# A change to a kernel

A Trainium2 kernel in Tile. Each change is traced through the code before it is run; then its result is given, and at the end why.

## The inputs

From the reference program:

~~~python
D_MODEL = 1024
BATCH = 1
SEQ = 1024
DEPTH = 2
GRID_W = 64
CTX_LEN = 256
N_MIXERS = 2
NORM_EPS = 1e-6
MLSTM_HEADS = 8
MLSTM_DV = D_MODEL // MLSTM_HEADS
MLSTM_DQK = MLSTM_DV // 2
MLSTM_QK_W = MLSTM_HEADS * MLSTM_DQK
MLSTM_V_W = MLSTM_HEADS * MLSTM_DV
MLSTM_O_W = MLSTM_V_W
MLSTM_GATE_W = 4 * MLSTM_HEADS
MLSTM_IN_W = 2 * MLSTM_QK_W + MLSTM_V_W + MLSTM_O_W + MLSTM_GATE_W
MLSTM_SPLITS = [MLSTM_QK_W, 2 * MLSTM_QK_W, 2 * MLSTM_QK_W + MLSTM_V_W, 2 * MLSTM_QK_W + MLSTM_V_W + MLSTM_O_W]
MLSTM_CHUNK = 64
GATE_SOFTCAP = 15.0
POOL_WINDOWS = (2, 4, 8, 16)
POOL_GROUPS = len(POOL_WINDOWS)
POOL_GW = D_MODEL // POOL_GROUPS
D_FF = 4 * D_MODEL
kernel_name = "hybrid_mlstm_pool_flow_backbone"
_drawn_inputs = setup_inputs
def setup_inputs(seed: int = 0) -> dict:
    key = jax.random.key(seed)
    ks = jax.random.split(key, 18)
    D = D_MODEL
    n_a = (DEPTH + 1) // N_MIXERS
    n_b = DEPTH // N_MIXERS
    def nrm(k, shape, s):
        return jax.random.normal(k, shape, jnp.float32) * s
    f_bias = jnp.linspace(3.0, 6.0, MLSTM_HEADS, dtype=jnp.float32)
    zeros_h = jnp.zeros((MLSTM_HEADS,), jnp.float32)
    gate_base = jnp.stack([zeros_h, f_bias, zeros_h, f_bias])
    return {
        "x": nrm(ks[0], (BATCH, SEQ, D), 1.0),
        "c": nrm(ks[1], (BATCH, D), 1.0),
        "ctx": nrm(ks[2], (BATCH, CTX_LEN, D), 1.0),
        "c_ctx": nrm(ks[3], (D,), 1.0),
        "ada_w": nrm(ks[4], (DEPTH, D, 6 * D), 0.5 * D ** -0.5),
        "ada_b": nrm(ks[5], (DEPTH, 6 * D), 0.02),
        "norm1_g": 1.0 + nrm(ks[6], (DEPTH, D), 0.02),
        "norm2_g": 1.0 + nrm(ks[7], (DEPTH, D), 0.02),
        "mlstm_w_in": nrm(ks[8], (n_a, D, MLSTM_IN_W), D ** -0.5),
        "mlstm_gate_b": gate_base + nrm(ks[9], (n_a, 4, MLSTM_HEADS), 0.1),
        "mlstm_norm_g": 1.0 + nrm(ks[10], (n_a, MLSTM_V_W), 0.02),
        "mlstm_w_out": nrm(ks[11], (n_a, MLSTM_V_W, D), MLSTM_V_W ** -0.5),
        "pool_w": nrm(ks[12], (n_b, POOL_GROUPS, POOL_GW, POOL_GW), POOL_GW ** -0.5),
        "pool_scale": 1.0 + nrm(ks[13], (n_b, D), 0.02),
        "mlp_w1": nrm(ks[14], (DEPTH, D, D_FF), D ** -0.5),
        "mlp_w2": nrm(ks[15], (DEPTH, D_FF, D), D_FF ** -0.5),
        "final_g": 1.0 + nrm(ks[16], (D,), 0.02),
    }
def setup_inputs(seed=0):
    import zlib
    import numpy as np
    out = dict(_drawn_inputs(seed))
    spreads = {}
    factors = {'norm1_g': 5.236,
     'norm2_g': 4.509,
     'mlstm_norm_g': 21.468,
     'pool_scale': 29.276,
     'final_g': 8.11}
    for name, (base, spread) in spreads.items():
        noise = np.random.default_rng([zlib.crc32(name.encode()), seed]).standard_normal(out[name].shape)
        drawn = base * np.exp(spread * noise) if base else spread * noise
        out[name] = __import__('jax').numpy.asarray(drawn.astype(out[name].dtype))
    for name, factor in factors.items():
        out[name] = (out[name] * factor).astype(out[name].dtype)
    return out
~~~

## The kernel

This version passes the check below. Parts that the changes do not touch are left out, as marked.

~~~python
from contextlib import ExitStack
import numpy as np
import concourse.bass as bass
import concourse.tile as tile
from concourse import mybir
from concourse._compat import with_exitstack
F32 = mybir.dt.float32
F32R = mybir.dt.float32r
AF = mybir.ActivationFunctionType
ALU = mybir.AluOpType
AX = mybir.AxisListType
P = 128
D = 1024
T = 1024
NCTX = 256
KT = 8
H = 8
DFF = 4096
NF = 32
EPS = 1e-6
LOW = 500
BP = 12
AH = 500
MA = 0
SH = 2
ST = 40
WA = 1
M0 = 15
F0 = 8
F1 = 4
NCH = 8
NEG = -1e30
WINDOWS = (2, 4, 8, 16)
V_ADAB = 0
V_N1 = 96
V_N2 = 112
V_MG = 128
V_PS = 136
V_FG = 144
V_NUM = 152
C_ID = 0
C_ONE = 128
class Net:
    def __init__(self, ctx, tc, io, dbg=None):
        self.tc = tc
        self.nc = tc.nc
        self.io = io
        self.ctx = ctx
        e = ctx.enter_context
        self.psA = e(tc.tile_pool(name="psA", bufs=1, space=bass.MemoryType.PSUM))
        self.bank = 0
        self.psN = e(tc.tile_pool(name="psN", bufs=2, space=bass.MemoryType.PSUM))
        self.psC = e(tc.tile_pool(name="psC", bufs=1, space=bass.MemoryType.PSUM))
        self.dr = e(tc.tile_pool(name="dr", bufs=1, space=bass.MemoryType.DRAM))
        self.sb = e(tc.tile_pool(name="sb", bufs=1))
        self.gx = ExitStack()
        self.gp = self.gx.enter_context(tc.tile_pool(name="gp", bufs=1))
        self.r = None
    def region(self, name, **bufs):
        if self.r is not None:
            self.rx.close()
        self.rx = ExitStack()
        self.bufs = bufs
        self.r = self.rx.enter_context(self.tc.tile_pool(name=name, bufs=1)) if name else None
    def t(self, shape, tag, bufs=1, dt=F32, name=None):
        return self.r.tile(shape, dt, name=name or tag, tag=tag, bufs=self.bufs.get(tag, bufs))
    def kept(self, shape, name):
        return self.gp.tile(shape, F32, name=name, tag=name, bufs=1)
    def fixed(self, shape, name, dt=F32):
        return self.sb.tile(shape, dt, name=name, tag=name, bufs=1)
    def small(self, shape, name, bufs=4):
        return self.sb.tile(shape, F32, name=name, tag=name, bufs=bufs)
    def op16(self, name):
        return self.sb.tile([P, 2, 512], F32R, name=name, tag="A", bufs=16)
    def tmp(self, shape, name, dt=F32):
        return self.sb.tile(shape, dt, name=name, tag="tmp", bufs=3)
    def tmr(self, shape, name, dt=F32):
        return self.sb.tile(shape, dt, name=name, tag="tmr", bufs=2)
    def raw(self, shape, name):
        return self.sb.tile(shape, F32, name=name, tag="wraw", bufs=2)
    def whl(self, shape, name, lo):
        return self.sb.tile(shape, F32R, name=name, tag="wl" if lo else "wh", bufs=2)
    def pa(self, shape, name="pa", bank=None):
        if bank is None:
            bank = self.bank
            self.bank = (bank + 1) % 3
        return self.psA.tile(shape, F32, name=name, tag=f"pa{bank}")
    def pn(self, name="pn"):
        return self.psN.tile([P, 2, 512], F32, name=name, tag="pn")
    def pc(self, shape, name="pc"):
        return self.psC.tile(shape, F32, name=name, tag="pc")
    def sub(self, src, hi, lo, eng=None):
        (eng or self.nc.vector).tensor_tensor(out=lo, in0=src, in1=hi.bitcast(F32), op=ALU.subtract)
    def split(self, src, hi, lo, eng=None):
        self.nc.scalar.activation(hi, src, AF.Copy)
        self.sub(src, hi, lo, eng)
    def mm3(self, out, lh, ll, rh, rl, start, stop):
        mm = self.nc.tensor.matmul
        mm(out=out, lhsT=lh, rhs=rh, start=start, stop=False)
        mm(out=out, lhsT=lh, rhs=rl, start=False, stop=False)
        mm(out=out, lhsT=ll, rhs=rh, start=False, stop=stop)
    def load_w(self, src, shape, name, eng=None):
        w = self.raw(shape, name)
        self.nc.sync.dma_start(out=w, in_=src)
        hi = self.whl(shape, name + "h", 0)
        lo = self.whl(shape, name + "l", 1)
        self.split(w, hi, lo, eng)
        return hi, lo
    def setup(self):
        nc = self.nc
        self.cst = self.fixed([P, 256], "cst")
        self.tri = self.t([P, 2, P], "tri")
        self.vec = self.fixed([P, V_NUM], "vec")
        self.scc = self.fixed([P, KT, 2], "scc")
        self.gb = self.fixed([P, 32], "gb")
        nc.sync.dma_start(out=self.scc, in_=self.io["cc"])
        nc.sync.dma_start(out=self.cst, in_=self.io["cst"][:, 0:256])
        nc.sync.dma_start(out=self.tri.rearrange("p a b -> p (a b)"), in_=self.io["cst"][:, 256:512])
        nc.sync.dma_start(out=self.vec, in_=self.io["vec"])
        nc.sync.dma_start(out=self.gb, in_=self.io["gb"])
        self.ident = self.cst[:, C_ID:C_ID + P]
        self.ones = self.cst[:, C_ONE:C_ONE + P]
        self.nhalf = self.fixed([P, 8], "nhalf")
        nc.vector.memset(self.nhalf, -0.5)
        e = self.fixed([P, KT, 2], "sce")
        nc.scalar.activation(e, self.scc, AF.Exp, scale=-1.0)
        nc.vector.tensor_scalar(out=e, in0=e, scalar1=1.0, scalar2=None, op0=ALU.add)
        nc.vector.reciprocal(out=e, in_=e)
        nc.vector.tensor_tensor(out=self.scc, in0=self.scc, in1=e, op=ALU.mult)
        self.mod = [self.fixed([P, 48], f"mod{l}") for l in range(2)]
        self.uh = [[[None] * 2 for _ in range(4)] for _ in range(2)]
        self.ul = [[[None] * 2 for _ in range(4)] for _ in range(2)]
        self.gsc = [self.fixed([P, 2, KT], f"gsc{l}") for l in range(2)]
        self.pg = self.fixed([P, KT], "pg")
    def silu_rows(self, parts):
        nc = self.nc
        self.sbc = self.t([P, 256 * len(parts)], "sbc")
        for n, q in enumerate(parts):
            ps = self.pc([P, 2, P])
            for k in range(2):
                dg = self.tmp([P, P], "dgs")
                nc.vector.tensor_scalar(out=dg, in0=self.ident, scalar1=self.scc[:, 2 * q + k, 0:1], scalar2=None, op0=ALU.mult)
                nc.tensor.matmul(out=ps[:, k, :], lhsT=self.ones, rhs=dg, start=True, stop=True)
            nc.scalar.activation(self.sbc[:, 256 * n:256 * n + 256], ps.rearrange("p a b -> p (a b)"), AF.Copy)
    def mod_col(self, l, i, out, q=0):
        nc = self.nc
        n = self.sbc.shape[-1]
        w = self.t([P, n], "ada0", 2)
        (nc.gpsimd if l else nc.sync).dma_start(out=w, in_=self.io["adaT"][48 * l + i - 16, :, 256 * q:256 * q + n])
        nc.vector.scalar_tensor_tensor(out=w, in0=w, scalar=1.0, in1=self.sbc, op0=ALU.mult, op1=ALU.mult, accum_out=out[:, i:i + 1])
    def mod_done(self, l, first):
        nc = self.nc
        s = self.mod[l][:, first:48]
        b = self.vec[:, V_ADAB + 48 * l + first:V_ADAB + 48 * l + 48]
        nc.vector.tensor_tensor(out=s, in0=s, in1=b, op=ALU.add)
        for which in range(2):
            if l == 0 and which == 0:
                continue
            sc = self.mod[l][:, 8:16] if which == 0 else self.mod[l][:, 32:40]
            o = (V_N1 if which == 0 else V_N2) + KT * l
            nc.vector.scalar_tensor_tensor(out=self.gsc[l][:, which, :], in0=sc, scalar=1.0, in1=self.vec[:, o:o + KT],
                                           op0=ALU.add, op1=ALU.mult)
        if l == 1:
            nc.vector.tensor_tensor(out=self.pg, in0=self.mod[1][:, 16:24], in1=self.vec[:, V_PS:V_PS + KT], op=ALU.mult)
    def rinv_bcast(self, ss, chunks, out):
        nc = self.nc
        pc = self.pc([P, 4, 2])
        for c in range(chunks):
            for i, s in enumerate(ss):
                nc.tensor.matmul(out=pc[:, c, :], lhsT=s[:, P * c:P * c + P], rhs=self.ones[:, 0:2], start=i == 0, stop=i == len(ss) - 1)
        r = self.small([P, 4], "rv")[:, 0:chunks]
        nc.vector.tensor_scalar(out=r, in0=pc[:, 0:chunks, 0], scalar1=1.0 / D, scalar2=EPS, op0=ALU.mult, op1=ALU.add)
        nc.gpsimd.tensor_tensor(out=r, in0=r, in1=self.nhalf[:, 0:chunks], op=ALU.pow)
        ps = self.pc([P, 512], "rbp")
        dg = self.tmp([P, chunks, P], "dgr")
        nc.vector.tensor_tensor(out=dg, in0=self.ident.unsqueeze(1).to_broadcast([P, chunks, P]),
                                in1=r.unsqueeze(2).to_broadcast([P, chunks, P]), op=ALU.mult)
        nc.tensor.matmul(out=ps[:, 0:P * chunks], lhsT=self.ones, rhs=dg.rearrange("p a b -> p (a b)"), start=True, stop=True)
        nc.scalar.activation(out, ps[:, 0:P * chunks], AF.Copy)
    def squares(self, tiles, eng=None, apart=0):
        nc = self.nc
        eng = eng or nc.vector
        n = tiles[0].shape[-1]
        acc = self.small([P, 512], "acc", 1)[:, 0:n]
        nc.scalar.activation(acc, tiles[0], AF.Square)
        self.acc = [acc]
        for i, x in enumerate(tiles[1:]):
            s = self.tmp([P, 512], "sq")[:, 0:n]
            nc.scalar.activation(s, x, AF.Square)
            if i + 1 < len(tiles) - apart:
                eng.tensor_tensor(out=acc, in0=acc, in1=s, op=ALU.add)
            else:
                self.acc.append(s)
            yield
    def norm_tile(self, x, gs, rb, sh, hi, lo, eng=None):
        nc = self.nc
        n = x.shape[-1]
        t = self.tmp([P, 512], "nt")[:, 0:n]
        nc.vector.scalar_tensor_tensor(out=t, in0=x, scalar=gs, in1=rb, op0=ALU.mult, op1=ALU.mult)
        nc.scalar.activation(hi, t, AF.Identity, bias=sh)
        nc.vector.scalar_tensor_tensor(out=lo, in0=t, scalar=sh, in1=hi.bitcast(F32), op0=ALU.add, op1=ALU.subtract)
    def ada_load(self, p):
        w = []
        for q in range(4):
            if p < 2:
                if q % 2 == 0:
                    t = self.t([P, KT, 288], ("wvh", "wvl")[q // 2], 2, F32R).bitcast(F32).rearrange("p k n -> p (k n)")
                w.append(t[:, 1024 * (q % 2):1024 * (q % 2) + 1024].rearrange("p (k n) -> p k n", k=2))
            else:
                w.append(self.op16("ada").bitcast(F32))
            self.nc.sync.dma_start(out=w[-1], in_=self.io["adaP"][p, q])
        return w
    def ada_rows(self, p, w, ms, gbias):
        nc = self.nc
        pr = self.pa([P, 512], "pr", 2 * (p % 2))
        for k in range(KT):
            nc.tensor.matmul(out=pr[0:2, :], lhsT=self.scc[:, k, :], rhs=w[k // 2][:, k % 2], start=k == 0, stop=k == KT - 1)
        row = self.tmp([2, 512], "row")
        nc.scalar.activation(row, pr[0:2, :], AF.Copy)
        pt = self.pa([P, 4, 2], "pt", 1)
        for i in range(4):
            nc.tensor.transpose(out=pt[:, i], in_=row[:, P * i:P * i + P], identity=self.cst[0:2, C_ID:C_ID + 2])
        for i in range(2):
            k = 2 * p + i
            nc.vector.tensor_scalar(out=ms[:, k, 0], in0=pt[:, i], scalar1=self.vec[:, V_ADAB + k:V_ADAB + k + 1], scalar2=None, op0=ALU.add)
            nc.vector.tensor_scalar(out=ms[:, k, 1], in0=pt[:, 2 + i], scalar1=self.vec[:, V_N1 + k:V_N1 + k + 1],
                                    scalar2=gbias[:, k:k + 1], op0=ALU.mult, op1=ALU.add)
    def front(self):
        nc = self.nc
        g = nc.gpsimd
        gbias = self.fixed([P, KT], "gbias")
        nc.vector.scalar_tensor_tensor(out=gbias, in0=self.vec[:, V_ADAB + 8:V_ADAB + 16], scalar=1.0,
                                       in1=self.vec[:, V_N1:V_N1 + KT], op0=ALU.add, op1=ALU.mult)
        ms = self.fixed([P, KT, 2, 2], "ms")
        self.x = [[None] * 2 for _ in range(4)]
        rbs = [self.tmr([P, 512], "rbx") for i in range(2)]
        self.xh = [[None] * 2 for _ in range(4)]
        self.xl = [[None] * 2 for _ in range(4)]
        def load(hf):
            for a in range(4):
                x = self.sb.tile([P, 2, 512], F32, name="x", tag="X", bufs=8)
                nc.sync.dma_start(out=x, in_=self.io["xT"][2 * a:2 * a + 2, :, 512 * hf:512 * hf + 512].rearrange("k p t -> p k t"))
                self.x[a][hf] = x
        def stats(hf):
            for _ in self.squares([self.x[k // 2][hf][:, k % 2] for k in range(KT)]):
                pass
            self.rinv_bcast(self.acc, 4, rbs[hf])
        def norm(p, hf):
            xh, xl = self.op16("xnh"), self.op16("xnl")
            for i in range(2):
                k = 2 * p + i
                self.norm_tile(self.x[p][hf][:, i], ms[:, k, 1, 0:1], rbs[hf], ms[:, k, 0, 0:1], xh[:, i], xl[:, i])
            self.xh[p][hf], self.xl[p][hf] = xh, xl
        w = [self.ada_load(0)]
        load(0)
        load(1)
        w.append(self.ada_load(1))
        W = [self.load_w(self.io["wk"][m], [P, KT, P], "wqk") for m in range(2)]
        w += [self.ada_load(p) for p in range(2, 4)]
        cs = []
        for a in range(2):
            c = self.t([P, 4, NCTX], "ada0", 2, name="ctxr")
            nc.sync.dma_start(out=c, in_=self.io["ctxT"][4 * a:4 * a + 4].rearrange("k p t -> p k t"))
            cs.append(c)
        self.ada_rows(0, w[0], ms, gbias)
        stats(0)
        stats(1)
        pk = [self.pn("pk0") for _ in range(2)]
        for p in range(4):
            if p < 3:
                self.ada_rows(p + 1, w[p + 1], ms, gbias)
            for hf in range(2):
                norm(p, hf)
            for m in range(2):
                for hf in range(2):
                    for i in range(2):
                        k = 2 * p + i
                        self.mm3(pk[m][:, hf], W[m][0][:, k], W[m][1][:, k], self.xh[p][hf][:, i], self.xl[p][hf][:, i], k == 0, k == KT - 1)
        self.kqd = self.dr.tile([10, 2, P, 2, 2, P], F32, name="kqd")
        for m in range(2):
            for hf in range(2):
                self.store_qk(pk[m][:, hf], 1, m, hf)
        self.ch = [self.t([P, 4, NCTX], "cnh", 2, F32R) for _ in range(2)]
        self.cl = [self.t([P, 4, NCTX], "cnl", 2, F32R) for _ in range(2)]
        rbc = self.small([P, 512], "rbs", 1)[:, 0:NCTX]
        for _ in self.squares([cs[k // 4][:, k % 4] for k in range(KT)], g):
            pass
        self.rinv_bcast(self.acc, 2, rbc)
        for k in range(KT):
            self.norm_tile(cs[k // 4][:, k % 4], ms[:, k, 1, 1:2], rbc, ms[:, k, 0, 1:2], self.ch[k // 4][:, k % 4], self.cl[k // 4][:, k % 4])
        for m in range(2):
            self.piece(W[m], 2, lambda ps: self.store_qk(ps, 1, m, 2))
    def xn(self, k, c, lo):
        if c < NCH:
            t = (self.xl if lo else self.xh)[k // 2][c // 4]
            return t[:, k % 2, P * (c % 4):P * (c % 4) + P]
        t = (self.cl if lo else self.ch)[k // 4]
        return t[:, k % 4, P * (c - NCH):P * (c - NCH) + P]
    def proj_v(self, side):
        nc = self.nc
        self.vd = self.dr.tile([10, P, H, P], F32, name="vd")
        self.G = self.t([P, 10, 32], "G")
        off = 0
        for g in range(4):
# ... lines 305 to 330 left out
            if g == 0:
                self.gates()
    def piece(self, w, hf, evac, bank=None):
        hi, lo = w
        ps = self.pa([P, NCTX if hf == 2 else 512], "pb", bank)
        for k in range(KT):
            if hf == 2:
                rh, rl = self.ch[k // 4][:, k % 4], self.cl[k // 4][:, k % 4]
            else:
                rh, rl = self.xh[k // 2][hf][:, k % 2], self.xl[k // 2][hf][:, k % 2]
            self.mm3(ps, hi[:, k], lo[:, k], rh, rl, k == 0, k == KT - 1)
        evac(ps)
    def store_qk(self, ps, which, m, hf):
        nc = self.nc
        n = 2 if hf == 2 else 4
        st = self.tmr([P, n, P], "qst")
        nc.scalar.activation(st, ps.rearrange("p (c t) -> p c t", t=P), AF.Copy, scale=1.0 if which else 0.125)
        nc.sync.dma_start(out=self.kqd[4 * hf:4 * hf + n, m // 2, :, which, m % 2].rearrange("c p t -> p c t"), in_=st)
    def proj_qk(self, which, tiles, halves, bank=None):
        for m in tiles:
            w = self.load_w(self.io["wk" if which else "wq"][m], [P, KT, P], "wqk")
            for hf in halves:
                self.piece(w, hf, lambda ps: self.store_qk(ps, which, m, hf), bank)
                yield
    def proj_o(self, hf, bank=None):
        nc = self.nc
        if hf == 0:
            self.od = self.dr.tile([NCH, 2, P, 4, P], F32, name="od")
        for m in range(KT):
            w = self.load_w(self.io["wo"][m], [P, KT, P], "wo")
            def evac(ps):
                t = self.tmr([P, 4, P], "ot")
                nc.scalar.activation(t, ps.rearrange("p (c t) -> p c t", t=P), AF.Sigmoid)
                nc.gpsimd.tensor_scalar(out=t, in0=t, scalar1=self.vec[:, V_MG + m:V_MG + m + 1], scalar2=None, op0=ALU.mult)
                nc.sync.dma_start(out=self.od[4 * hf:4 * hf + 4, m // 4, :, m % 4].rearrange("c p t -> p c t"), in_=t)
            self.piece(w, hf, evac, 1 + m % 2)
            yield
    def gates(self):
# ... lines 369 to 371 left out
        pool = [[self.sb.tile([P, D], F32, name="gt", tag=w, bufs=2), 0] for w in ("wh", "wl")]
        def t(shape):
            n = int(np.prod(shape[1:]))
            s = pool[0] if pool[0][1] + n <= D else pool[1]
            s[1] += n
            ap = s[0][0:shape[0], s[1] - n:s[1]]
            if len(shape) == 3:
                return ap.rearrange("p (a b) -> p a b", b=shape[2])
            if len(shape) == 4:
                return ap.rearrange("p (a b c) -> p a b c", b=shape[2], c=shape[3])
            return ap
        G = self.G
# ... lines 384 to 415 left out
        row = t([P, P])
# ... lines 417 to 462 left out
        self.nmd = self.dr.tile([NCH, 2, 2, 4, P], F32, name="nmd")
        self.wid = self.dr.tile([NCH * 2, 2, 2, 2, P], F32, name="wid")
# ... lines 465 to 468 left out
        pn = self.pc([P, P], "pgn")
# ... lines 470 to 473 left out
    def scan_setup(self):
        nc = self.nc
        self.vs = [self.t([P, 4, 130], f"v{i}") for i in range(4)]
        for t in self.vs:
            nc.gpsimd.memset(t[:, :, P:130], 1.0)
        self.qbd = [self.t([P, 2, 2, P], f"qbd{i}") for i in range(2)]
        self.Cf = [self.t([P, 2, 260], f"cf{i}") for i in range(2)]
        self.Cb = [self.t([P, 2, 260], f"cb{i}") for i in range(6)]
        for t in self.qbd + self.Cf + self.Cb:
            nc.gpsimd.memset(t, 0.0)
        self.nv = 0
        self.cbd = self.dr.tile([NCH, 2, P, 2, 260], F32, name="cbd")
    def values(self, c, i):
        v = self.vs[self.nv % 4]
        self.nv += 1
        self.nc.sync.dma_start(out=v[:, :, 0:P], in_=self.vd[c, :, 4 * i:4 * i + 4])
        return v
    def update(self, c, i, d, k, v, old, new, psum):
        nc = self.nc
        pk = self.pc([P, 2, P], "pk")
        for j in range(2):
            nc.tensor.transpose(out=pk[:, j], in_=k[:, j], identity=self.ident)
        wk = self.t([P, 4, 64], "wk", 2)
        w = self.ws[:, d, c, 4 * i:4 * i + 4].unsqueeze(2).to_broadcast([P, 4, 64])
        nc.vector.tensor_tensor(out=wk, in0=pk.rearrange("p j (a d) -> p (j a) d", a=2), in1=w, op=ALU.mult)
        wk = wk.rearrange("p (j a) d -> p j (a d)", a=2)
        for j in range(2):
            pu = psum(j)
            nc.tensor.matmul(out=pu, lhsT=wk[:, j], rhs=v[:, 2 * j:2 * j + 2].rearrange("p a v -> p (a v)"), start=True, stop=True)
            for a in range(2):
# ... lines 504 to 506 left out
                else:
                    nc.vector.scalar_tensor_tensor(out=new[r, j, cs], in0=old[r, j, cs], scalar=self.al[r, d, c, 2 * i + j:2 * i + j + 1],
                                                   in1=pu[r, cs], op0=ALU.mult, op1=ALU.add)
    def keys(self, c, i):
        k = self.t([P, 2, 2, P], "qk", 2, name="kr")
        self.nc.sync.dma_start(out=k[:, 1], in_=self.kqd[c, i, :, 1])
        return k[:, 1]
    def backward_states(self):
        nc = self.nc
        def psum():
            pn = self.pn("pu")
            return lambda j: pn[:, j, 0:260]
# ... lines 519 to 537 left out
    def unit(self, c, i):
# ... lines 539 to 543 left out
        E = self.t([P, 2, 4, P], "E", 2)
# ... lines 545 to 563 left out
        ps = self.pa([P, 4, P], "psc", 0)
# ... lines 565 to 567 left out
        W = []
# ... lines 569 to 574 left out
        for j in range(2):
# ... lines 576 to 587 left out
            for a in range(2):
# ... lines 589 to 591 left out
                jk = self.tmr([P, P], "jk")
                nc.scalar.activation(jk, hb[:, h], AF.Square, accum_out=ssq[:, h:h + 1])
        if c < NCH - 1:
            self.update(c, i, 0, qk[:, 1], vs, self.Cf[i], self.Cf[i], lambda j: self.pc([P, 260], "pu"))
        v.tensor_scalar(out=ssq, in0=ssq, scalar1=1.0 / P, scalar2=EPS, op0=ALU.mult, op1=ALU.add)
        g.tensor_tensor(out=ssq, in0=ssq, in1=self.nhalf[:, 0:4], op=ALU.pow)
        g.tensor_tensor(out=hb, in0=hb, in1=ssq.unsqueeze(2).to_broadcast([P, 4, P]), op=ALU.mult)
        so = self.t([P, 4, P], "so", 2)
        nc.sync.dma_start(out=so, in_=self.od[c, i])
        if c % 4 == 0 and i == 0:
            self.yh = [self.op16("yh") for _ in range(4)]
            self.yl = [self.op16("yl") for _ in range(4)]
        py = self.pa([P, 4, P], "py", 1)
        for h in range(4):
            nc.tensor.transpose(out=py[:, h], in_=hb[:, h], identity=self.ident)
        y = so
        v.tensor_tensor(out=y, in0=py, in1=so, op=ALU.mult)
        for b in range(2):
            self.split(y[:, 2 * b:2 * b + 2], self.yh[2 * i + b][:, :, o:o + P], self.yl[2 * i + b][:, :, o:o + P])
    def out_proj(self, hf, yh, yl):
        nc = self.nc
        for m in range(KT):
            hi, lo = self.load_w(self.io["wout"][m], [P, KT, P], "wo")
            ps = self.pa([P, 512], "po", 2)
            for k in range(KT):
                self.mm3(ps, hi[:, k], lo[:, k], yh[k // 2][:, k % 2], yl[k // 2][:, k % 2], k == 0, k == KT - 1)
            x = self.x[m // 2][hf][:, m % 2]
            nc.vector.scalar_tensor_tensor(out=x, in0=ps, scalar=self.mod[0][:, 16 + m:17 + m], in1=x, op0=ALU.mult, op1=ALU.add)
            yield
    def rstd(self, hf, eng=None, lo=0, n=512, apart=0):
        rb = self.small([P, 512], "rbs", 1)[:, 0:n]
        yield from self.squares([self.x[k // 2][hf][:, k % 2, lo:lo + n] for k in range(KT)], eng, apart)
        self.rinv_bcast(self.acc, n // P, rb)
        self.rb = rb
        yield
    def norm(self, l, hf, share=False):
        g = self.nc.gpsimd
        yield from self.rstd(hf, g if share == 1 else None)
        rb = self.rb
        for a in range(4):
            uh, ul = self.op16("uh"), self.op16("ul")
            self.uh[l][a][hf], self.ul[l][a][hf] = uh, ul
            for i in range(2):
                k = 2 * a + i
                gs, sh = self.gsc[l][:, 1, k:k + 1], self.mod[l][:, 24 + k:25 + k]
                if share and i:
                    t = self.tmp([P, 512], "nt")
                    g.tensor_tensor(out=t, in0=self.x[a][hf][:, i], in1=rb, op=ALU.mult)
                    self.nc.scalar.activation(t, t, AF.Identity, bias=sh, scale=gs)
                    self.split(t, uh[:, i], ul[:, i])
                else:
                    self.norm_tile(self.x[a][hf][:, i], gs, rb, sh, uh[:, i], ul[:, i])
                yield
    def up(self, l, fb, halves):
        nc = self.nc
        for hf in halves:
            self.hh[hf] = [self.t([P, 2, 512], "h", 8, F32R, "hh") for _ in range(2)]
            self.hl[hf] = [self.t([P, 2, 512], "h", 8, F32R, "hl") for _ in range(2)]
        for i in range(4):
            hi, lo = self.load_w(self.io["w1"][l, 4 * fb + i], [P, KT, P], "w1", self.weng)
            for hf in halves:
                ps = self.pa([P, 512], "pu1")
                for k in range(KT):
                    self.mm3(ps, hi[:, k], lo[:, k], self.uh[l][k // 2][hf][:, k % 2], self.ul[l][k // 2][hf][:, k % 2], k == 0, k == KT - 1)
                r = self.tmr([P, 512], "r")
                nc.scalar.activation(r, ps, AF.Relu)
                nc.vector.scalar_tensor_tensor(out=r, in0=ps, scalar=0.0, in1=r, op0=ALU.max, op1=ALU.mult)
                self.split(r, self.hh[hf][i // 2][:, i % 2], self.hl[hf][i // 2][:, i % 2])
                yield
    def load_down(self, l, fb, i):
        nc = self.nc
        if i == 0:
            self.w2h, self.w2l = [], []
        w = self.raw([P, D], "w2r")
        nc.sync.dma_start(out=w, in_=self.io["w2"][l, 4 * fb + i])
        hi = self.t([P, D], "w2h", 4, F32R)
        lo = self.t([P, D], "w2l", 4, F32R)
        self.split(w, hi, lo, self.weng)
        self.w2h.append(hi)
        self.w2l.append(lo)
    def down(self, l, fb, halves, n=512):
        for i in range(4):
            self.load_down(l, fb, i)
        for hf in halves:
            yield from self.down_part(l, hf, 0, n)
    def down_part(self, l, hf, lo, n):
        nc = self.nc
        for a in range(4):
            pn = self.pa([P, 2, n], "pd") if n == 256 and a % 2 else self.pn()
            for i in range(2):
                m = 2 * a + i
                for f in range(4):
                    self.mm3(pn[:, i, 0:n], self.w2h[f][:, P * m:P * m + P], self.w2l[f][:, P * m:P * m + P],
                             self.hh[hf][f // 2][:, f % 2, lo:lo + n], self.hl[hf][f // 2][:, f % 2, lo:lo + n], f == 0, f == 3)
                x = self.x[a][hf][:, i, lo:lo + n]
                nc.vector.scalar_tensor_tensor(out=x, in0=pn[:, i, 0:n], scalar=self.mod[l][:, 40 + m:41 + m], in1=x, op0=ALU.mult, op1=ALU.add)
            yield
    def block(self, l, fb, halves, n=512):
        yield from self.up(l, fb, halves)
        yield from self.down(l, fb, halves, n)
    def pool(self, hf):
        nc = self.nc
        v = nc.vector
        g = nc.gpsimd
        yield from self.rstd(hf, g)
        rb = self.rb
        for a in range(4):
            inv = self.small([P, 64], "inv", 2)
            nc.sync.dma_start(out=inv, in_=self.io["inv"][:, a])
            if a % 2 == 0:
                pw = self.op16("pw").bitcast(F32).rearrange("p a (b c) -> p a b c", b=2)
                for b in range(2):
                    nc.sync.dma_start(out=pw[:, b], in_=self.io["poolw"][a + b].rearrange("c p d -> p c d"))
            pt = self.op16("pt").bitcast(F32)
            for i in range(2):
# ... lines 707 to 738 left out
    def mixer1(self, hf):
        yield from self.pool(hf)
        yield from self.norm(1, hf, SH)
# ... lines 742 to 759 left out
    def weave(self, main, sides, ahead=0):
        n = 0
        done = [0] * len(sides)
        for _ in main:
            n += 1
            for i, (g, steps, total) in enumerate(sides):
                self.tc.cur_priority -= ahead
                while done[i] < steps * n / total:
                    next(g, None)
                    done[i] += 1
                self.tc.cur_priority += ahead
        for g, _, _ in sides:
            for _ in g:
                pass
    def low(self, gen, n):
        p = self.tc.cur_priority
        self.tc.cur_priority = p + LOW
        for _ in range(n):
            next(gen, None)
        self.tc.cur_priority = p + self.tc.cur_priority - p - LOW
    def chain(self, *gens):
        for g in gens:
            yield from g
    def take(self, gen, n):
        for _ in range(n):
            next(gen, None)
            yield
    def mods0(self):
        self.silu_rows(range(4))
        for i in range(16, 48):
            self.mod_col(0, i, self.mod[0])
            yield
        self.mod_done(0, 16)
    def mods1(self):
        part = self.fixed([P, 48], "modp")
        for q in range(4):
            self.silu_rows((q,))
            for i in range(48):
                self.mod_col(1, i, part if q else self.mod[1], q)
                if i % 2:
                    yield
            if q:
                self.nc.vector.tensor_tensor(out=self.mod[1], in0=self.mod[1], in1=part, op=ALU.add)
        self.mod_done(1, 0)
    def run(self):
        self.weng = None
        self.region("r1")
        self.setup()
        self.front()
        mods = self.mods0()
        self.proj_v(lambda: next(mods, None))
        for _ in mods:
            pass
        for _ in self.proj_qk(1, (2, 3), (0, 1, 2)):
            pass
        self.region("r2")
        self.scan_setup()
        self.weave(self.chain(self.proj_qk(0, range(4), (0,)), self.proj_o(0), self.proj_o(1)), [(self.backward_states(), 20, BP)], AH)
        fill = self.proj_qk(0, range(4), (1,), 2)
        for u in range(16):
            if u == 8:
                self.low(fill, 99)
                fill = self.out_proj(0, self.yh, self.yl)
            self.unit(u // 2, u % 2)
            if u >= 8 or u % 2:
                self.low(fill, 1)
        self.low(fill, 99)
        self.region(None)
        self.gx.close()
        self.region("r3", ada0=3)
        self.weave(self.out_proj(1, self.yh, self.yl), [(self.norm(0, 0), 18, 6)])
        self.hh, self.hl = [None, None], [None, None]
        self.weave(self.up(0, 0, [0]), [(self.norm(0, 1), 18, 4)])
        h0 = self.hh[0], self.hl[0]
        for _ in self.up(0, 0, [1]):
            pass
        for _ in self.down(0, 0, [0, 1]):
# ... lines 837 to 849 left out
        for _ in self.block(1, 7, [0]):
# ... lines 851 to 853 left out
        for _ in self.final(1, 256, 256):
            pass
        self.rx.close()
def host_arrays(x, c, ctx, c_ctx, ada_w, ada_b, norm1_g, norm2_g, mlstm_w_in, mlstm_gate_b,
                mlstm_norm_g, mlstm_w_out, pool_w, pool_scale, mlp_w1, mlp_w2, final_g):
    A = np.ascontiguousarray
    o = {}
    o["xT"] = A(x[0].T).reshape(KT, P, T)
    o["ctxT"] = A(ctx[0].T).reshape(KT, P, NCTX)
    o["cc"] = A(np.stack([c[0].reshape(KT, P), c_ctx.reshape(KT, P)], -1).transpose(1, 0, 2))
    a0 = ada_w[0][:, :2048].reshape(4, 2, P, 2, 4, 2, P)
    o["adaP"] = A(a0.transpose(4, 0, 2, 1, 3, 5, 6)).reshape(4, 4, P, 2, 512)
    at = np.concatenate([ada_w[0][:, 2048:], ada_w[1]], 1)
    o["adaT"] = A(at.T).reshape(80, P, D)
    def cols(t):
        return t.reshape(-1, P).T
    o["vec"] = A(np.concatenate([cols(ada_b[0]), cols(ada_b[1]), cols(norm1_g), cols(norm2_g), cols(mlstm_norm_g),
                                 cols(pool_scale), cols(final_g)], 1))
    s = np.arange(P)
    inv = np.zeros((4, 64), np.float32)
    for i, w in enumerate(WINDOWS):
        t = np.arange(64)
        inv[i] = w / (np.minimum(t - w // 2 + w, 64) - np.maximum(t - w // 2, 0))
    o["cst"] = A(np.concatenate([np.eye(P), np.ones((P, P)), s[:, None] <= s[None, :], s[:, None] >= s[None, :]], 1).astype(np.float32))
    o["inv"] = A(np.broadcast_to(inv, (P, 4, 64)))
    w = mlstm_w_in[0]
    gcol = [3072 + 8 * g + h for g in (0, 2, 1, 3) for h in range(H)]
    o["wv"] = A(np.concatenate([w[:, gcol], w[:, 1024:2048]], 1)).reshape(KT, P, 1056)
    gb = mlstm_gate_b[0][[0, 2, 1, 3]].reshape(1, 32)
    o["gb"] = A(np.broadcast_to(gb, (P, 32)))
    def stat(m):
        return A(m.reshape(KT, P, -1, P).transpose(2, 1, 0, 3))
    o["wq"] = stat(w[:, 0:512])
    o["wk"] = stat(w[:, 512:1024])
    o["wo"] = stat(w[:, 2048:3072])
    o["wout"] = stat(mlstm_w_out[0])
    o["poolw"] = A(pool_w[0].reshape(4, 2, P, 256))
    o["w1"] = np.stack([stat(mlp_w1[l]) for l in range(2)])
    o["w2"] = A(mlp_w2.reshape(2, NF, P, D))
    return o
@with_exitstack
def net_kernel(ctx, tc, io):
    Net(ctx, tc, io).run()
def kernel(**inputs):
# ... lines 898 to 900 left out
    arrays, io = {}, {}
    for name, a in host_arrays(**{k: np.asarray(v) for k, v in inputs.items()}).items():
        arrays[f"in_{name}"] = a
        io[name] = nc.dram_tensor(f"in_{name}", a.shape, mybir.dt.from_np(a.dtype), kind="ExternalInput").ap()
    io["outT"] = nc.dram_tensor("out_T", (KT, P, T), F32, kind="ExternalOutput").ap()
# ... lines 906 to 910 left out
~~~

## The check

Each version is built for the chip and then run in the instruction-level simulator with its race detector on. The run must end, and the outputs must be finite and agree with the reference within bounds. A version can fail by a data race, a semaphore race, a deadlock, NaN or inf, wrong values, a read of memory that it has not written, or a refusal by the build. The simulator fills memory that was never written with NaN and refuses most reads of bytes that still belong to an earlier tile. Tile gives a tile its slot at its first write; tiles of one tag take their slots in the order in which the code first writes them, while other ready work may be reordered; a deadlock over slots is found when the kernel is built.

## Change 1, to the kernel above

~~~diff
--- before.py
+++ after.py
@@ -27,6 +27,12 @@
 WA = 1
 M0 = 15
 F0 = 8
+AP = (1, 3)
+SQ = ()
+RP = (3,)
+WARM = 0
+LD = (4, 0, 6, 7, 1, 5, 2, 3)
+ORD = "S0 R0 S1 R1 N00 N01 K00 K01 R2 N10 N11 K10 K11 R3 C N20 N21 K20 K21 N30 N31 K30 K31"
 F1 = 4
 NCH = 8
 NEG = -1e30
@@ -108,25 +114,31 @@
         return hi, lo
     def setup(self):
         nc = self.nc
-        self.cst = self.fixed([P, 256], "cst")
+        self.cst = self.fixed([P, 258], "cst")
         self.tri = self.t([P, 2, P], "tri")
         self.vec = self.fixed([P, V_NUM], "vec")
         self.scc = self.fixed([P, KT, 2], "scc")
         self.gb = self.fixed([P, 32], "gb")
         nc.sync.dma_start(out=self.scc, in_=self.io["cc"])
-        nc.sync.dma_start(out=self.cst, in_=self.io["cst"][:, 0:256])
-        nc.sync.dma_start(out=self.tri.rearrange("p a b -> p (a b)"), in_=self.io["cst"][:, 256:512])
+        nc.sync.dma_start(out=self.cst, in_=self.io["cst"][:, 0:258])
+        nc.sync.dma_start(out=self.tri.rearrange("p a b -> p (a b)"), in_=self.io["cst"][:, 258:514])
         nc.sync.dma_start(out=self.vec, in_=self.io["vec"])
         nc.sync.dma_start(out=self.gb, in_=self.io["gb"])
         self.ident = self.cst[:, C_ID:C_ID + P]
         self.ones = self.cst[:, C_ONE:C_ONE + P]
         self.nhalf = self.fixed([P, 8], "nhalf")
         nc.vector.memset(self.nhalf, -0.5)
+        z = self.tmr([P, 512], "warm")
+        nc.gpsimd.memset(z, 0.0)
+        for _ in range(WARM):
+            nc.tensor.matmul(out=self.pc([P, 512], "warm"), lhsT=z[:, 0:P], rhs=z, start=True, stop=True)
         e = self.fixed([P, KT, 2], "sce")
         nc.scalar.activation(e, self.scc, AF.Exp, scale=-1.0)
         nc.vector.tensor_scalar(out=e, in0=e, scalar1=1.0, scalar2=None, op0=ALU.add)
         nc.vector.reciprocal(out=e, in_=e)
         nc.vector.tensor_tensor(out=self.scc, in0=self.scc, in1=e, op=ALU.mult)
+        self.sccs = self.fixed([P, KT, 4], "sccs", F32R)
+        self.split(self.scc, self.sccs[:, :, 0:2], self.sccs[:, :, 2:4])
         self.mod = [self.fixed([P, 48], f"mod{l}") for l in range(2)]
         self.uh = [[[None] * 2 for _ in range(4)] for _ in range(2)]
         self.ul = [[[None] * 2 for _ in range(4)] for _ in range(2)]
@@ -145,9 +157,14 @@
     def mod_col(self, l, i, out, q=0):
         nc = self.nc
         n = self.sbc.shape[-1]
-        w = self.t([P, n], "ada0", 2)
-        (nc.gpsimd if l else nc.sync).dma_start(out=w, in_=self.io["adaT"][48 * l + i - 16, :, 256 * q:256 * q + n])
-        nc.vector.scalar_tensor_tensor(out=w, in0=w, scalar=1.0, in1=self.sbc, op0=ALU.mult, op1=ALU.mult, accum_out=out[:, i:i + 1])
+        w = self.tmp([P, n], "adat") if l else self.t([P, n], "ada0", 2)
+        (nc.gpsimd if l else nc.sync).dma_start(out=w, in_=self.io["adaT"][48 * l + i - 16, :, n * q:n * q + n])
+        s = nc.vector.scalar_tensor_tensor(out=w, in0=w, scalar=1.0, in1=self.sbc, op0=ALU.mult, op1=ALU.mult, accum_out=out[:, i:i + 1])
+        if l:
+            self.behind(s)
+    def behind(self, ins):
+        if self.mark is not None:
+            self.tc.add_manual_dep(ins.ins, self.mark.ins.name, mybir.DependencyInfo(mybir.DependencyClass.NoSync, mybir.DependencyReason.DATA))
     def mod_done(self, l, first):
         nc = self.nc
         s = self.mod[l][:, first:48]
@@ -168,6 +185,9 @@
         for c in range(chunks):
             for i, s in enumerate(ss):
                 nc.tensor.matmul(out=pc[:, c, :], lhsT=s[:, P * c:P * c + P], rhs=self.ones[:, 0:2], start=i == 0, stop=i == len(ss) - 1)
+        self.rinv(pc, chunks, out)
+    def rinv(self, pc, chunks, out):
+        nc = self.nc
         r = self.small([P, 4], "rv")[:, 0:chunks]
         nc.vector.tensor_scalar(out=r, in0=pc[:, 0:chunks, 0], scalar1=1.0 / D, scalar2=EPS, op0=ALU.mult, op1=ALU.add)
         nc.gpsimd.tensor_tensor(out=r, in0=r, in1=self.nhalf[:, 0:chunks], op=ALU.pow)
@@ -213,13 +233,26 @@
     def ada_rows(self, p, w, ms, gbias):
         nc = self.nc
         pr = self.pa([P, 512], "pr", 2 * (p % 2))
-        for k in range(KT):
-            nc.tensor.matmul(out=pr[0:2, :], lhsT=self.scc[:, k, :], rhs=w[k // 2][:, k % 2], start=k == 0, stop=k == KT - 1)
-        row = self.tmp([2, 512], "row")
-        nc.scalar.activation(row, pr[0:2, :], AF.Copy)
+        mm = nc.tensor.matmul
+        split = p in RP
+        n = 4 if split else 2
+        for q in range(4):
+            if split:
+                hi = self.t([P, 2, 512], "ada0", 2, F32R, "adah")
+                lo = self.op16("adal")
+                self.split(w[q], hi, lo, nc.gpsimd if q in AP else None)
+            for i in range(2):
+                k = 2 * q + i
+                if split:
+                    mm(out=pr[0:4, :], lhsT=self.sccs[:, k, :], rhs=hi[:, i], start=k == 0, stop=False)
+                    mm(out=pr[0:4, :], lhsT=self.sccs[:, k, :], rhs=lo[:, i], start=False, stop=k == KT - 1)
+                else:
+                    mm(out=pr[0:2, :], lhsT=self.scc[:, k, :], rhs=w[q][:, i], start=k == 0, stop=k == KT - 1)
+        row = self.tmp([n, 512], "row")
+        nc.scalar.activation(row, pr[0:n, :], AF.Copy)
         pt = self.pa([P, 4, 2], "pt", 1)
         for i in range(4):
-            nc.tensor.transpose(out=pt[:, i], in_=row[:, P * i:P * i + P], identity=self.cst[0:2, C_ID:C_ID + 2])
+            nc.tensor.matmul(out=pt[:, i], lhsT=row[:, P * i:P * i + P], rhs=self.cst[0:n, 256:258], start=True, stop=True)
         for i in range(2):
             k = 2 * p + i
             nc.vector.tensor_scalar(out=ms[:, k, 0], in0=pt[:, i], scalar1=self.vec[:, V_ADAB + k:V_ADAB + k + 1], scalar2=None, op0=ALU.add)
@@ -242,7 +275,16 @@
                 nc.sync.dma_start(out=x, in_=self.io["xT"][2 * a:2 * a + 2, :, 512 * hf:512 * hf + 512].rearrange("k p t -> p k t"))
                 self.x[a][hf] = x
         def stats(hf):
-            for _ in self.squares([self.x[k // 2][hf][:, k % 2] for k in range(KT)]):
+            if hf in SQ:
+                pc = self.pc([P, 4, 2])
+                for k in range(KT):
+                    s = self.tmp([P, 512], "sq")
+                    nc.scalar.activation(s, self.x[k // 2][hf][:, k % 2], AF.Square)
+                    for c in range(4):
+                        nc.tensor.matmul(out=pc[:, c, :], lhsT=s[:, P * c:P * c + P], rhs=self.ones[:, 0:2], start=k + c == 0, stop=k + c == KT + 2)
+                self.rinv(pc, 4, rbs[hf])
+                return
+            for _ in self.squares([self.x[k // 2][hf][:, k % 2] for k in range(KT)], None):
                 pass
             self.rinv_bcast(self.acc, 4, rbs[hf])
         def norm(p, hf):
@@ -251,31 +293,29 @@
                 k = 2 * p + i
                 self.norm_tile(self.x[p][hf][:, i], ms[:, k, 1, 0:1], rbs[hf], ms[:, k, 0, 0:1], xh[:, i], xl[:, i])
             self.xh[p][hf], self.xl[p][hf] = xh, xl
-        w = [self.ada_load(0)]
-        load(0)
-        load(1)
-        w.append(self.ada_load(1))
-        W = [self.load_w(self.io["wk"][m], [P, KT, P], "wqk") for m in range(2)]
-        w += [self.ada_load(p) for p in range(2, 4)]
+        w, W = [None] * 4, [None] * 2
+        for s in LD:
+            if s < 4:
+                w[s] = self.ada_load(s)
+            elif s < 6:
+                load(s - 4)
+            else:
+                W[s - 6] = self.load_w(self.io["wk"][s - 6], [P, KT, P], "wqk")
         cs = []
-        for a in range(2):
-            c = self.t([P, 4, NCTX], "ada0", 2, name="ctxr")
-            nc.sync.dma_start(out=c, in_=self.io["ctxT"][4 * a:4 * a + 4].rearrange("k p t -> p k t"))
-            cs.append(c)
-        self.ada_rows(0, w[0], ms, gbias)
-        stats(0)
-        stats(1)
         pk = [self.pn("pk0") for _ in range(2)]
-        for p in range(4):
-            if p < 3:
-                self.ada_rows(p + 1, w[p + 1], ms, gbias)
-            for hf in range(2):
-                norm(p, hf)
+        def keys(p, hf):
             for m in range(2):
-                for hf in range(2):
-                    for i in range(2):
-                        k = 2 * p + i
-                        self.mm3(pk[m][:, hf], W[m][0][:, k], W[m][1][:, k], self.xh[p][hf][:, i], self.xl[p][hf][:, i], k == 0, k == KT - 1)
+                for i in range(2):
+                    k = 2 * p + i
+                    self.mm3(pk[m][:, hf], W[m][0][:, k], W[m][1][:, k], self.xh[p][hf][:, i], self.xl[p][hf][:, i], k == 0, k == KT - 1)
+        def ctx_load():
+            for a in range(2):
+                c = self.t([P, 4, NCTX], "ada0", 2, name="ctxr")
+                nc.sync.dma_start(out=c, in_=self.io["ctxT"][4 * a:4 * a + 4].rearrange("k p t -> p k t"))
+                cs.append(c)
+        step = {"S": stats, "R": lambda p: self.ada_rows(p, w[p], ms, gbias), "N": norm, "K": keys, "C": ctx_load}
+        for o in ORD.split():
+            step[o[0]](*[int(i) for i in o[1:]])
         self.kqd = self.dr.tile([10, 2, P, 2, 2, P], F32, name="kqd")
         for m in range(2):
             for hf in range(2):
@@ -608,11 +648,11 @@
         v.tensor_tensor(out=y, in0=py, in1=so, op=ALU.mult)
         for b in range(2):
             self.split(y[:, 2 * b:2 * b + 2], self.yh[2 * i + b][:, :, o:o + P], self.yl[2 * i + b][:, :, o:o + P])
-    def out_proj(self, hf, yh, yl):
+    def out_proj(self, hf, yh, yl, bank=None):
         nc = self.nc
         for m in range(KT):
             hi, lo = self.load_w(self.io["wout"][m], [P, KT, P], "wo")
-            ps = self.pa([P, 512], "po", 2)
+            ps = self.pa([P, 512], "po", bank)
             for k in range(KT):
                 self.mm3(ps, hi[:, k], lo[:, k], yh[k // 2][:, k % 2], yl[k // 2][:, k % 2], k == 0, k == KT - 1)
             x = self.x[m // 2][hf][:, m % 2]
@@ -655,7 +695,7 @@
                     self.mm3(ps, hi[:, k], lo[:, k], self.uh[l][k // 2][hf][:, k % 2], self.ul[l][k // 2][hf][:, k % 2], k == 0, k == KT - 1)
                 r = self.tmr([P, 512], "r")
                 nc.scalar.activation(r, ps, AF.Relu)
-                nc.vector.scalar_tensor_tensor(out=r, in0=ps, scalar=0.0, in1=r, op0=ALU.max, op1=ALU.mult)
+                self.mark = nc.vector.scalar_tensor_tensor(out=r, in0=ps, scalar=0.0, in1=r, op0=ALU.max, op1=ALU.mult)
                 self.split(r, self.hh[hf][i // 2][:, i % 2], self.hl[hf][i // 2][:, i % 2])
                 yield
     def load_down(self, l, fb, i):
@@ -678,13 +718,15 @@
         nc = self.nc
         for a in range(4):
             pn = self.pa([P, 2, n], "pd") if n == 256 and a % 2 else self.pn()
+            late = a == 0 and n == 512
+            for f, i in [(f, i) for i in range(2) for f in range(3 if late else 4)] + [(3, i) for i in range(2) if late]:
+                m = 2 * a + i
+                self.mm3(pn[:, i, 0:n], self.w2h[f][:, P * m:P * m + P], self.w2l[f][:, P * m:P * m + P],
+                         self.hh[hf][f // 2][:, f % 2, lo:lo + n], self.hl[hf][f // 2][:, f % 2, lo:lo + n], f == 0, f == 3)
             for i in range(2):
                 m = 2 * a + i
-                for f in range(4):
-                    self.mm3(pn[:, i, 0:n], self.w2h[f][:, P * m:P * m + P], self.w2l[f][:, P * m:P * m + P],
-                             self.hh[hf][f // 2][:, f % 2, lo:lo + n], self.hl[hf][f // 2][:, f % 2, lo:lo + n], f == 0, f == 3)
                 x = self.x[a][hf][:, i, lo:lo + n]
-                nc.vector.scalar_tensor_tensor(out=x, in0=pn[:, i, 0:n], scalar=self.mod[l][:, 40 + m:41 + m], in1=x, op0=ALU.mult, op1=ALU.add)
+                self.mark = nc.vector.scalar_tensor_tensor(out=x, in0=pn[:, i, 0:n], scalar=self.mod[l][:, 40 + m:41 + m], in1=x, op0=ALU.mult, op1=ALU.add)
             yield
     def block(self, l, fb, halves, n=512):
         yield from self.up(l, fb, halves)
@@ -792,12 +834,11 @@
         self.mod_done(0, 16)
     def mods1(self):
         part = self.fixed([P, 48], "modp")
-        for q in range(4):
-            self.silu_rows((q,))
+        for q in range(2):
+            self.silu_rows((2 * q, 2 * q + 1))
             for i in range(48):
                 self.mod_col(1, i, part if q else self.mod[1], q)
-                if i % 2:
-                    yield
+                yield
             if q:
                 self.nc.vector.tensor_tensor(out=self.mod[1], in0=self.mod[1], in1=part, op=ALU.add)
         self.mod_done(1, 0)
@@ -819,14 +860,15 @@
         for u in range(16):
             if u == 8:
                 self.low(fill, 99)
-                fill = self.out_proj(0, self.yh, self.yl)
+                fill = self.out_proj(0, self.yh, self.yl, 2)
             self.unit(u // 2, u % 2)
             if u >= 8 or u % 2:
                 self.low(fill, 1)
         self.low(fill, 99)
         self.region(None)
         self.gx.close()
-        self.region("r3", ada0=3)
+        self.region("r3")
+        self.mark = None
         self.weave(self.out_proj(1, self.yh, self.yl), [(self.norm(0, 0), 18, 6)])
         self.hh, self.hl = [None, None], [None, None]
         self.weave(self.up(0, 0, [0]), [(self.norm(0, 1), 18, 4)])
@@ -874,7 +916,7 @@
     for i, w in enumerate(WINDOWS):
         t = np.arange(64)
         inv[i] = w / (np.minimum(t - w // 2 + w, 64) - np.maximum(t - w // 2, 0))
-    o["cst"] = A(np.concatenate([np.eye(P), np.ones((P, P)), s[:, None] <= s[None, :], s[:, None] >= s[None, :]], 1).astype(np.float32))
+    o["cst"] = A(np.concatenate([np.eye(P), np.ones((P, P)), s[:, None] % 2 == np.arange(2), s[:, None] <= s[None, :], s[:, None] >= s[None, :]], 1).astype(np.float32))
     o["inv"] = A(np.broadcast_to(inv, (P, 4, 64)))
     w = mlstm_w_in[0]
     gcol = [3072 + 8 * g + h for g in (0, 2, 1, 3) for h in range(H)]
~~~

### Trace

1. The diff, in order.
- Constants AP, SQ, RP, WARM, LD, ORD.
- `setup`: `cst` is 258 wide, `tri` reads columns 258:514, a `warm` tile goes in tag tmr, and a new F32R tile `sccs` [P,8,4] appears.
- `mod_col`: layer 1 moves from tag ada0 to tag tmp; the column offset becomes `n * q`; `behind` is added.
- `rinv` is cut out of `rinv_bcast`.
- `ada_rows`: a split path for p=3 (tags ada0 and A), and a matmul where the transpose was.
- `stats`: a branch on SQ.
- `front`: loads ordered by LD, steps by ORD.
- `out_proj`: a bank argument.
- `up` and `down_part`: `self.mark`, and a new matmul order.
- `mods1`: two passes in place of four.
- `run`: bank 2 passed, ada0=3 dropped, mark initialised.
- Host `cst`: two extra columns.

2. Host `cst`. `s[:, None] % 2 == np.arange(2)` parses as `(s%2)==[0,1]`, shape [128,2]. The widths are 128+128+2+128+128 = 514. `tri` takes 258:514, which is exactly the two triangular blocks. `C_ID` and `C_ONE` keep their places. The DMA of 0:258 fills the whole widened tile, so 256:258 has a writer before `ada_rows` reads it.

3. `warm`. The tile is memset by gpsimd in SBUF and never read, since `range(WARM)` is empty. Does a write-only tile hold a tmr slot? The existing `jk` tile is also only written, and rotates. Tag tmr then goes warm, rbx0, rbx1 over two slots: rbx1 follows the memset, which depends on nothing later. The next tmr tiles are `qst`, written after every N step has read both rbx tiles. No cycle arises.

4. `sccs`. `self.split(self.scc, self.sccs[:, :, 0:2], self.sccs[:, :, 2:4])` follows the SiLU multiply. Both halves are written, so all four columns of `sccs[:, k, :]` exist. Rows of `pr` are hi·c, hi·c_ctx, lo·c, lo·c_ctx. The last matmul uses `cst[0:4, 256:258]` = [[1,0],[0,1],[1,0],[0,1]], which adds rows 0+2 and 1+3: the full value for c and c_ctx. With n=2 the same columns form the 2×2 identity, so the transpose is reproduced. The weights enter as hi and lo, both multiplied by all four columns, so all four products are present.

5. `pr` accumulation at p=3. The first matmul has k=0 with `hi`, start=True; the 16th has k=7 with `lo`, stop=True. The lo matmul at k=0 has start=False and adds on bits just set. Bank 2*(3%2)=2. `pt` has four start=True matmuls in one bank: each clears bits, but not data, as the Trainium skill's PSUM page states, and each column pair is written once. No partial sum is lost. Operands pair F32R with F32R and F32 with F32.

6. Loads by LD=(4,0,6,7,1,5,2,3): load(0), ada 0, W0, W1, ada 1, load(1), ada 2, ada 3. All eight entries appear once. Tags wvh and wvl each get one tile from ada 0 and one from ada 1: two slots, two tiles. Tag X takes 8 of 8. W takes two slots each of wh, wl and wraw.

7. Tag A, 16 slots, in code order. Tiles 1-8 are w[2] and w[3]; N00, N01, N10, N11 take 9-16. R3's `adal` are 17-20 and need a free slot each. R2 stands before N10 in ORD, so w[2]'s four are released by matmuls traced earlier. N20 and N21 (21-24) need w[3], which is released after R3's splits. N30 and N31 (25-28) need `adal`, released after R3's matmuls. At the end 16 xh/xl tiles are live. Could the ring lock? Every wait points to code written earlier, so it cannot.

8. Tag ada0, two slots of 4 KiB. `adah` is allocated four times: q=2 waits for the matmuls of q=0, which need only `hi` and `lo` of q=0. C follows R3 and loads the two `ctxr` after `adah` 2 and 3 are read. mods0 reuses the slots after the context norm. All tiles are 4 KiB, so there is no growth.

9. ORD dependencies. N00 needs `ms` of p=0 (R0) and rbs[0] (S0): both earlier. N01 needs S1. N1x needs R1, N2x needs R2, N3x needs R3. Is a K read before its N? K00 and K01 follow N00 and N01, and so on to K30 and K31. `cs` is filled by C before the context squares. In `pk[m][:, hf]` each hf is one whole 2 KiB bank, start at k=0 and stop at k=7; four groups are open in four banks, so no start clears another group.

10. `stats`: SQ is empty, so the new branch is not taken. `self.squares(..., None)` falls to vector as before. `rinv` receives the same `pc`. Tag acc has one buffer; S1 waits for S0's matmuls, written earlier.

11. `mods1`. n = 512, q = 0 and 1, offsets 0 and 512. `silu_rows((0,1))` then `((2,3))` give rows 0:512 and 512:1024: products align. Yields are 2·48 = 96, the old 4·24 = 96. `part` is written in all 48 columns at q=1, then added once. For mods0, n=1024 and q=0, offset 0. The `adat` tile is [P,512], 2 KiB, no larger than other tmp tiles. In r3 `sbc` grows by 1 KiB while ada0's three 1 KiB slots go.

12. `behind`. The edge runs from the layer-1 vector instruction to `self.mark`, an earlier vector instruction in `up` or `down_part`. Is NoSync enough? Both are on the same engine and no data passes between them; it only orders. Could it close a cycle with tmp slots? The mark is traced earlier, and tmp slots go in code order, so the mark never needs a later slot. `self.mark = None` precedes the first r3 generator. The printed call omits a `reason` argument; whether that argument has a default is not shown, a small residual risk. Where mods1 is woven lies in left-out lines of `run`.

13. `down_part`. For `late`, a=0 and n=512: (0,0),(1,0),(2,0),(0,1),(1,1),(2,1),(3,0),(3,1). Two groups are open at once: does i=1's start clear group i=0? `pn` is [P,2,512] F32, so i=0 and i=1 lie in different 2 KiB banks, and the zero region is one bank. With n=256 the `pa` tile [P,2,256] shares one bank, but `late` is false and i=0 finishes f=3 before i=1 starts; its data survive the clearing of bits. Evacuation comes after both, by vector, with one PSUM input.

14. `out_proj`. With bank 2 it matches the old first use; with None it rotates over three pa tags, each tile read by vector before its slot returns.

15. Weighing. No step produced a fault. The riskiest new access is R3's `adal` write into the A ring at its full count; it is closed by `R2 N10 N11 ... R3` in ORD, which frees four slots earlier in code order. The remaining doubt is the builder's view of `add_manual_dep` and of the four-column F32R stationary operand. The forecast is a pass.

Verdict before the run: it passes the check (chance of passing: 86 in 100).

### Result

The version passed the check.

## Why change 1 passed

A near version deadlocked:

~~~text
DeadlockException: Deadlock detected!
Tile adah_166 (needed by I-167, InstActivation from kernel.py::96) is waiting for a slot of tag 'ada0' of pool 'r1' (bufs=2); all of that tag's slots are held by ctxr_161, ctxr_163.
Tile inv_10383 (needed by I-10384, InstDMACopy from kernel.py::708) is waiting for a slot of tag 'inv' (without tag= or offset=, a tile's tag is its name) of pool 'sb' (bufs=2); all of that tag's slots are held by inv_10234, inv_10319.
Tile acc_241 (needed by I-242, InstActivation from kernel.py::188) is waiting for a slot of tag 'acc' (without tag= or offset=, a tile's tag is its name) of pool 'sb' (bufs=1); all of that tag's slots are held by acc_205.
[cut]
~~~

From that version to this one (the hunks that bear on the fault; 10 others are left out):

~~~diff
--- before.py
+++ after.py
@@ -28,5 +28,10 @@
 M0 = 15
 F0 = 8
-AP = ()
+AP = (1, 3)
+SQ = ()
+RP = (3,)
+WARM = 0
+LD = (4, 0, 6, 7, 1, 5, 2, 3)
+ORD = "S0 R0 S1 R1 N00 N01 K00 K01 R2 N10 N11 K10 K11 R3 C N20 N21 K20 K21 N30 N31 K30 K31"
 F1 = 4
 NCH = 8
@@ -208,25 +225,33 @@
             if p < 2:
                 if q % 2 == 0:
-                    t = self.t([P, KT, 288], ("wvh", "wvl")[q // 2], 2, F32R).rearrange("p k n -> p (k n)")
+                    t = self.t([P, KT, 288], ("wvh", "wvl")[q // 2], 2, F32R).bitcast(F32).rearrange("p k n -> p (k n)")
                 w.append(t[:, 1024 * (q % 2):1024 * (q % 2) + 1024].rearrange("p (k n) -> p k n", k=2))
             else:
-                w.append(self.op16("ada"))
-            self.nc.sync.dma_start(out=w[-1].bitcast(F32), in_=self.io["adaP"][p, q])
+                w.append(self.op16("ada").bitcast(F32))
+            self.nc.sync.dma_start(out=w[-1], in_=self.io["adaP"][p, q])
         return w
     def ada_rows(self, p, w, ms, gbias):
         nc = self.nc
         pr = self.pa([P, 512], "pr", 2 * (p % 2))
+        mm = nc.tensor.matmul
+        split = p in RP
+        n = 4 if split else 2
         for q in range(4):
-            hi = self.t([P, 2, 512], "ada0", 2, F32R, "adah")
-            self.split(w[q].bitcast(F32), hi, w[q], nc.gpsimd if q % 4 in AP else None)
+            if split:
+                hi = self.t([P, 2, 512], "ada0", 2, F32R, "adah")
+                lo = self.op16("adal")
+                self.split(w[q], hi, lo, nc.gpsimd if q in AP else None)
             for i in range(2):
-                s = self.sccs[:, 2 * q + i, :]
-                nc.tensor.matmul(out=pr[0:4, :], lhsT=s, rhs=hi[:, i], start=q + i == 0, stop=False)
-                nc.tensor.matmul(out=pr[0:4, :], lhsT=s, rhs=w[q][:, i], start=False, stop=q + i == 4)
-        row = self.tmp([4, 512], "row")
-        nc.scalar.activation(row, pr[0:4, :], AF.Copy)
+                k = 2 * q + i
+                if split:
+                    mm(out=pr[0:4, :], lhsT=self.sccs[:, k, :], rhs=hi[:, i], start=k == 0, stop=False)
+                    mm(out=pr[0:4, :], lhsT=self.sccs[:, k, :], rhs=lo[:, i], start=False, stop=k == KT - 1)
+                else:
+                    mm(out=pr[0:2, :], lhsT=self.scc[:, k, :], rhs=w[q][:, i], start=k == 0, stop=k == KT - 1)
+        row = self.tmp([n, 512], "row")
+        nc.scalar.activation(row, pr[0:n, :], AF.Copy)
         pt = self.pa([P, 4, 2], "pt", 1)
         for i in range(4):
-            nc.tensor.matmul(out=pt[:, i], lhsT=row[:, P * i:P * i + P], rhs=self.cst[0:4, 256:258], start=True, stop=True)
+            nc.tensor.matmul(out=pt[:, i], lhsT=row[:, P * i:P * i + P], rhs=self.cst[0:n, 256:258], start=True, stop=True)
         for i in range(2):
             k = 2 * p + i
@@ -260,29 +294,27 @@
                 self.norm_tile(self.x[p][hf][:, i], ms[:, k, 1, 0:1], rbs[hf], ms[:, k, 0, 0:1], xh[:, i], xl[:, i])
             self.xh[p][hf], self.xl[p][hf] = xh, xl
-        load(0)
-        w = [self.ada_load(0)]
-        W = [self.load_w(self.io["wk"][m], [P, KT, P], "wqk") for m in range(2)]
-        load(1)
-        w.append(self.ada_load(1))
-        w += [self.ada_load(p) for p in range(2, 4)]
+        w, W = [None] * 4, [None] * 2
+        for s in LD:
+            if s < 4:
+                w[s] = self.ada_load(s)
+            elif s < 6:
+                load(s - 4)
+            else:
+                W[s - 6] = self.load_w(self.io["wk"][s - 6], [P, KT, P], "wqk")
         cs = []
-        for a in range(2):
-            c = self.t([P, 4, NCTX], "ada0", 2, name="ctxr")
-            nc.sync.dma_start(out=c, in_=self.io["ctxT"][4 * a:4 * a + 4].rearrange("k p t -> p k t"))
-            cs.append(c)
-        self.ada_rows(0, w[0], ms, gbias)
-        stats(0)
-        stats(1)
         pk = [self.pn("pk0") for _ in range(2)]
-        for p in range(4):
-            if p < 3:
-                self.ada_rows(p + 1, w[p + 1], ms, gbias)
-            for hf in range(2):
-                norm(p, hf)
+        def keys(p, hf):
             for m in range(2):
-                for hf in range(2):
-                    for i in range(2):
-                        k = 2 * p + i
-                        self.mm3(pk[m][:, hf], W[m][0][:, k], W[m][1][:, k], self.xh[p][hf][:, i], self.xl[p][hf][:, i], k == 0, k == KT - 1)
+                for i in range(2):
+                    k = 2 * p + i
+                    self.mm3(pk[m][:, hf], W[m][0][:, k], W[m][1][:, k], self.xh[p][hf][:, i], self.xl[p][hf][:, i], k == 0, k == KT - 1)
+        def ctx_load():
+            for a in range(2):
+                c = self.t([P, 4, NCTX], "ada0", 2, name="ctxr")
+                nc.sync.dma_start(out=c, in_=self.io["ctxT"][4 * a:4 * a + 4].rearrange("k p t -> p k t"))
+                cs.append(c)
+        step = {"S": stats, "R": lambda p: self.ada_rows(p, w[p], ms, gbias), "N": norm, "K": keys, "C": ctx_load}
+        for o in ORD.split():
+            step[o[0]](*[int(i) for i in o[1:]])
         self.kqd = self.dr.tile([10, 2, P, 2, 2, P], F32, name="kqd")
         for m in range(2):
~~~

The easiest place to break is tag `ada0`. Its two slots serve both the `ctxr` tiles and the new `adah` tiles of `ada_rows`.

A `ctxr` slot is free only after the context `norm_tile`, which reads `ms[:, k, 1, 1:2]` for k up to 7. Those columns come from `ada_rows`, and a split `ada_rows` must first write `adah`. If both `ctxr` tiles are written first, each side waits for the other.

The near version did that. It wrote the `ctxr` loads before `self.ada_rows(0, w[0], ms, gbias)` and took an `adah` in every call. The message names the pair: `adah_166` waits on `ada0` (bufs=2), held by `ctxr_161, ctxr_163`. The `acc` and `inv` entries are likely consequences.

Here the loads sit in `ctx_load`, and `ORD` puts `C` after `R3`. `RP = (3,)` limits `adah` to that call, so all four are written before the first `ctxr`. The third `adah` waits only for the readers of the first, the subtract in `split` and the matmuls, all written earlier, so the tag drains.

The order comes from the statement of the check: tiles of one tag are first written in code order. Tile releases a slot only after every access to its tile. The original kernel also loaded `ctxr` early, but its `ada_rows` used no `ada0` tile.

On a chip. No chip run of this version is shown, and a pass in the simulator leaves that open.

The trace in hindsight. Step 8 decided it: "C follows R3 and loads the two `ctxr` after `adah` 2 and 3 are read". It did not spell out that the reverse order closes a cycle through `ms`, and step 15 ranked the A ring above it.

One clause is false. Step 8 says the matmuls of q=0 "need only `hi` and `lo` of q=0"; they also read `self.sccs[:, k, :]` and write `pr` in bank 2. Both are available from earlier code, so the conclusion stands.

The other counts hold: 514 columns, 28 tag A allocations with 16 live, 96 yields.

The pass settles that the build accepts the four-column F32R operand. It likely settles `add_manual_dep` without `reason`; step 12 rightly left the weaving of `mods1` to unprinted lines.

To carry over. When a change puts a new tile into a small shared slot tag, check whether the tiles written before it in that tag are released only by work that needs the new tile. Here, with both `ctxr` tiles in the two slots of `ada0`, the context loads could not both be written before the last split `ada_rows`.
